# A change to a kernel

A Trainium2 kernel in Tile. Each change is traced through the code before it is run; then its result is given, and at the end why.

## The inputs

From the reference program:

~~~python
D_MODEL = 2048
BATCH = 1
SEQ = 512
DEPTH = 1
DEC_BATCH = 8
DEC_SEQ = 1
PAST_LEN = 2048
PAGE_SIZE = 128
D_MIX = D_MODEL
M_WIDTH = D_MIX // 2
M_HEADS = 4
M_DK = M_WIDTH // M_HEADS
M_CHUNK = 128
C_WIDTH = D_MIX // 4
CONV_K = 31
CONV_BUF = CONV_K - 1
A_WIDTH = D_MIX - M_WIDTH - C_WIDTH
HEAD_DIM = 64
A_HEADS = A_WIDTH // HEAD_DIM
KV_HEADS = 2
GROUP = A_HEADS // KV_HEADS
WINDOW = 128
A_BLOCK = WINDOW
ALPHA = (2 * DEPTH) ** 0.25
BETA = (8 * DEPTH) ** -0.25
LN_EPS = 1e-5
IN_SPLITS = (M_WIDTH, M_WIDTH, M_WIDTH, M_WIDTH, M_HEADS, M_HEADS, M_WIDTH,
             C_WIDTH, C_WIDTH, C_WIDTH,
             A_WIDTH, KV_HEADS * HEAD_DIM, KV_HEADS * HEAD_DIM, A_WIDTH)
D_IN = sum(IN_SPLITS)
kernel_name = 'hymba_mlstm_conformer_swa_decode_step'
_drawn_inputs = setup_inputs
def setup_inputs(seed: int = 0) -> dict:
    key = jax.random.key(seed)
    ks = jax.random.split(key, 24)
    nrm = jax.random.normal
    n_buf = min(WINDOW, PAST_LEN)
    return {
        'x_prompt': nrm(ks[0], (BATCH, SEQ, D_MODEL), jnp.float32),
        'x_sample': nrm(ks[1], (DEC_BATCH, DEC_SEQ, D_MODEL), jnp.float32),
        'state_C': 0.5 * nrm(ks[2], (DEPTH, DEC_BATCH, M_HEADS, M_DK, M_DK), jnp.float32),
        'state_n': 0.5 * nrm(ks[3], (DEPTH, DEC_BATCH, M_HEADS, M_DK), jnp.float32),
        'state_m': nrm(ks[4], (DEPTH, DEC_BATCH, M_HEADS), jnp.float32),
        'state_conv': 0.5 * nrm(ks[5], (DEPTH, DEC_BATCH, CONV_BUF, C_WIDTH), jnp.float32),
        'cache_k': nrm(ks[6], (DEPTH, DEC_BATCH, n_buf, KV_HEADS, HEAD_DIM), jnp.float32),
        'cache_v': nrm(ks[7], (DEPTH, DEC_BATCH, n_buf, KV_HEADS, HEAD_DIM), jnp.float32),
        'w_in': nrm(ks[8], (DEPTH, D_MODEL, D_IN), jnp.float32) * (D_MODEL ** -0.5),
        'w_out': nrm(ks[9], (DEPTH, D_MIX, D_MODEL), jnp.float32) * (D_MIX ** -0.5) * BETA,
        'b_igate': 0.1 * nrm(ks[10], (DEPTH, M_HEADS), jnp.float32),
        'b_fgate': 3.0 + 3.0 * jax.random.uniform(ks[11], (DEPTH, M_HEADS), jnp.float32),
        'm_norm_g': 1.0 + 0.1 * nrm(ks[12], (DEPTH, M_WIDTH), jnp.float32),
        'conv_w': nrm(ks[13], (DEPTH, CONV_K, C_WIDTH), jnp.float32) * (CONV_K ** -0.5),
        'conv_b': 0.02 * nrm(ks[14], (DEPTH, C_WIDTH), jnp.float32),
        'conv_ln_g': 1.0 + 0.1 * nrm(ks[15], (DEPTH, C_WIDTH), jnp.float32),
        'conv_ln_b': 0.02 * nrm(ks[16], (DEPTH, C_WIDTH), jnp.float32),
        'sinks': 0.5 * nrm(ks[17], (DEPTH, A_HEADS), jnp.float32),
        'ln_g': 1.0 + 0.1 * nrm(ks[18], (DEPTH, D_MODEL), jnp.float32),
        'ln_b': 0.02 * nrm(ks[19], (DEPTH, D_MODEL), jnp.float32),
    }
def setup_inputs(seed=0):
    import zlib
    import numpy as np
    out = dict(_drawn_inputs(seed))
    spreads = {}
    factors = {'m_norm_g': 5.036,
     'conv_b': 8.0,
     'conv_ln_g': 5.309,
     'conv_ln_b': 34.082,
     'sinks': 64.0,
     'ln_b': 2.932}
    for name, (base, spread) in spreads.items():
        noise = np.random.default_rng([zlib.crc32(name.encode()), seed]).standard_normal(out[name].shape)
        drawn = base * np.exp(spread * noise) if base else spread * noise
        out[name] = __import__('jax').numpy.asarray(drawn.astype(out[name].dtype))
    for name, factor in factors.items():
        out[name] = (out[name] * factor).astype(out[name].dtype)
    return out
~~~

## The kernel

This version passes the check below. Parts that the changes do not touch are left out, as marked.

~~~python
from contextlib import ExitStack
from itertools import chain
import concourse.bass as bass
import concourse.tile as tile
from concourse import mybir
from concourse.masks import make_identity
F32 = mybir.dt.float32
F32R = mybir.dt.float32r
AF = mybir.ActivationFunctionType
ALU = mybir.AluOpType
AX = mybir.AxisListType
P = 128
T = 512
NB = 8
TT = T + NB
HALF = TT // 2
NK = 16
NH = 4
DK = 256
CONVK = 31
EPS = 1e-5
# ... lines 22 to 28 stand in the diff
SAMPLE_W = 24
M_COST = 2.3
BUDGET2 = 1.6
MAN = {mybir.EngineType.PE, mybir.EngineType.DVE, mybir.EngineType.Activation}
# ... lines 33 to 40 stand in the diff
C_MG, C_CB, C_LG, C_LB, C_CW, C_SINK, C_BI, C_SM = 0, 8, 12, 16, 20, 144, 145, 146
C_N = 154
ORDER = [("ak", 0), ("av", 0)] + [("aq", _j) for _j in range(4)]
for _h in range(NH):
    ORDER += [(_n, 2 * _h + _e) for _n in ("mq", "mk", "mv") for _e in range(2)]
for _j in range(4):
    ORDER += [("cg", _j), ("cu", _j)]
ORDER += [("mo", _j) for _j in range(8)] + [("mz", _j) for _j in range(8)]
ORDER += [("az", _j) for _j in range(4)] + [("cz", _j) for _j in range(4)]
NE = len(ORDER)
TURNED = {(_i // 4, _i // 2 % 2, _i % 2): (_i - 1,) for _i in range(1, 9)}
TURNED.update({(3, 0, 1): (8, 9, 10, 11), (3, 1, 0): (12, 13, 14), (3, 1, 1): (15,)})
CONV0 = ORDER.index(("cg", 0))
KEPT = [(3, _k) for _k in range(1, 5)]
PIECES = []
for _q in range(3):
    for _k in range(8):
        PIECES.append((_q, _k))
        if (_q, _k) in EARLY:
            PIECES.append(KEPT[EARLY.index((_q, _k))])
PIECES += [(3, _k) for _k in (0, 5, 6, 7)]
def body(tc, ctx, A, O):
    nc = tc.nc
    V, S, G, PE, SP = nc.vector, nc.scalar, nc.gpsimd, nc.tensor, nc.sync
    const = ctx.enter_context(tc.tile_pool(name="const", bufs=1))
    res = ctx.enter_context(tc.tile_pool(name="res", bufs=1))
    wp = ctx.enter_context(tc.tile_pool(name="wp", bufs=3))
    work = ctx.enter_context(tc.tile_pool(name="work", bufs=1))
    psA = ctx.enter_context(tc.tile_pool(name="psA", bufs=3, space=bass.MemoryType.PSUM))
    psB = ctx.enter_context(tc.tile_pool(name="psB", bufs=5, space=bass.MemoryType.PSUM))
    dram = ctx.enter_context(tc.tile_pool(name="dram", bufs=1, space=bass.MemoryType.DRAM))
    uid = [0]
    def nm(s):
        uid[0] += 1
# ... lines 75 to 88 stand in the diff
    G.dma_start(out=cst, in_=A["cst"])
    sink = const.tile([P, 8], F32, name="sink")
    G.dma_start(out=sink, in_=A["sinks"].partition_broadcast(P))
    nsink = const.tile([P, 8], F32, name="nsink")
    V.tensor_scalar(out=nsink, in0=sink, scalar1=-1.0, scalar2=None, op0=ALU.mult)
    mhalf = const.tile([P, 1], F32, name="mhalf")
    V.memset(mhalf, -0.5)
    zrow = const.tile([NH, P], F32, name="zrow")
    V.memset(zrow, 0.0)
    mmask = const.tile([P, P], F32, name="mmask")
# ... lines 99 to 112 stand in the diff
    def merged(k):
        if MG[k // 2] is None:
            MG[k // 2] = big()[:, 0:2 * TT].rearrange("p (e t) -> p e t", e=2)
        return MG[k // 2][:, k % 2, :]
    def split(hi, lo, raw):
        S.copy(out=hi, in_=raw)
        V.tensor_tensor(out=lo, in0=raw, in1=hi.bitcast(F32), op=ALU.subtract)
    xh, xl = [None] * NK, [None] * NK
    def x_tile(tag, dt=F32R):
        return res.tile([P, TT], dt, tag=tag, bufs=NK, name=nm(tag))
    def x_slots(k):
        xh[k], xl[k] = x_tile("xh"), x_tile("xl")
    stream = [A["w_in"][e, hf] for hf in range(2) for e in range(2)]
    stream += [A["w_in"][e, hf] for e in range(2, NE) for hf in range(2)]
    stream += [A["w_out"][d, hf] for d in range(NK) for hf in range(2)]
    b2 = len(stream)
    stream += [A["w_out2"][q4, kp] for q4, kp in PIECES]
    kept = [b2 + i for i, pc in enumerate(PIECES) if pc in KEPT]
    raws, parts = {}, {}
# ... lines 132 to 144 stand in the diff
        while pos[1] < min(n, len(stream)):
# ... lines 146 to 161 stand in the diff
            pos[1] += 1
            w_load(i + 1 + ahead[0])
    def mm3(out, wh, wl, h, l, start, stop):
        PE.matmul(out, lhsT=wh, rhs=h, start=start, stop=False)
        PE.matmul(out, lhsT=wl, rhs=h, start=False, stop=False)
        PE.matmul(out, lhsT=wh, rhs=l, start=False, stop=stop)
    HS = (slice(0, HALF), slice(HALF, TT))
    def stats(dst, src):
        V.bn_stats(out=dst, in_=src)
    def rstd(out, var, rows):
        V.tensor_scalar(out=out, in0=var, scalar1=EPS, scalar2=None, op0=ALU.add)
        n = out.shape[-1]
# ... lines 174 to 180 stand in the diff
            Gp = ps[hf]
            S.copy(out=tmp[0:4, HS[hf]], in_=Gp[64:68, 0:HALF])
            S.copy(out=tmp[32:36, HS[hf]], in_=Gp[96:100, 0:HALF])
            V.scalar_tensor_tensor(out=ig[:, HS[hf]], in0=Gp[0:4, 0:HALF], scalar=cst[0:4, C_BI:C_BI + 1],
                                   in1=tmp[0:4, HS[hf]], op0=ALU.add, op1=ALU.add)
            V.scalar_tensor_tensor(out=z[:, HS[hf]], in0=Gp[32:36, 0:HALF], scalar=cst[32:36, C_BI:C_BI + 1],
                                   in1=tmp[32:36, HS[hf]], op0=ALU.add, op1=ALU.add)
        V.scalar_tensor_tensor(out=e, in0=z, scalar=-1.0, in1=z, op0=ALU.mult, op1=ALU.max)
        S.activation(out=e, in_=e, func=AF.Exp, scale=-1.0)
        S.activation(out=e, in_=e, func=AF.Ln, bias=1.0)
        lf = z
        V.scalar_tensor_tensor(out=lf, in0=z, scalar=0.0, in1=e, op0=ALU.min, op1=ALU.subtract)
        b = mid()[0:4, :]
        for c in range(4):
            cs = slice(c * P, (c + 1) * P)
            V.tensor_tensor_scan(out=b[:, cs], data0=lf[:, cs], data1=zrow, initial=0.0,
                                 op0=ALU.add, op1=ALU.add)
        V.tensor_copy(out=b[:, T:TT], in_=lf[:, T:TT])
        u = R[0:4, :]
        V.tensor_tensor(out=u, in0=ig, in1=b, op=ALU.subtract)
        sm = cst[0:4, C_SM:C_SM + NB]
        M = mid()[0:4, :]
        mc = tiny()[0:4, :]
        for c in range(4):
            cs = slice(c * P, (c + 1) * P)
            V.tensor_tensor_scan(out=M[:, cs], data0=u[:, cs], data1=u[:, cs],
                                 initial=0.0 if c == 0 else mc[:, c - 1:c], op0=ALU.max, op1=ALU.max)
            V.tensor_tensor(out=mc[:, c:c + 1], in0=b[:, (c + 1) * P - 1:(c + 1) * P],
                            in1=M[:, (c + 1) * P - 1:(c + 1) * P], op=ALU.add)
        V.tensor_tensor(out=M[:, T:TT], in0=sm, in1=u[:, T:TT], op=ALU.max)
        m = b
        V.tensor_tensor(out=m, in0=b, in1=M, op=ALU.add)
        SP.dma_start(out=O["mp"], in_=m[:, T - 1:T])
        SP.dma_start(out=O["ms"], in_=m[:, T:TT])
        S.activation(out=R[64:68, :], in_=m, func=AF.Exp, scale=-1.0)
        nM = ig
        V.tensor_scalar(out=nM, in0=M, scalar1=-1.0, scalar2=None, op0=ALU.mult)
        SP.dma_start(out=rowsD[0], in_=nM)
        sx = mc[:, 8:24]
        V.tensor_tensor(out=sx[:, 0:8], in0=sm, in1=M[:, T:TT], op=ALU.subtract)
        V.tensor_tensor(out=sx[:, 8:16], in0=u[:, T:TT], in1=M[:, T:TT], op=ALU.subtract)
        for c in range(4):
            cs = slice(c * P, (c + 1) * P)
            S.activation(out=R[32:36, cs], in_=M[:, cs], func=AF.Exp, scale=-1.0,
                         bias=0.0 if c == 0 else mc[:, c - 1:c])
            S.activation(out=R[96:100, cs], in_=u[:, cs], func=AF.Exp,
                         bias=nM[:, (c + 1) * P - 1:(c + 1) * P])
        S.activation(out=R[32:36, T:TT], in_=sx[:, 0:8], func=AF.Exp)
        S.activation(out=R[96:100, T:TT], in_=sx[:, 8:16], func=AF.Exp)
        SP.dma_start(out=rowsD[1], in_=R[32:36, :])
        SP.dma_start(out=rowsD[2], in_=R[96:100, :])
    def gates_flip():
        yield WAIT
        yield WAIT
# ... lines 235 to 240 stand in the diff
        V.tensor_copy(out=ST, in_=pt.rearrange("p (c g h) -> p c g h", c=4, g=4)[:, :, :, 0:NH])
        pt = bank()
        PE.transpose(out=pt[0:NB, 0:P], in_=R[:, T:TT], identity=ident)
        V.tensor_copy(out=SS, in_=pt[0:NB, 0:P].rearrange("p (g h) -> p g h", g=4)[:, :, 0:NH])
    cw = cst[:, C_CW:C_CW + 4 * CONVK].rearrange("p (j k) -> p j k", j=4)
    conv_ay = [None] * 4
    conv_sig = [None] * 4
    cstate = {}
    def conv_state():
        t = big()[:, 0:4 * NB * CONVK].rearrange("p (j b k) -> p j b k", j=4, b=NB)
        cstate["t"] = t
        for j in range(4):
            SP.dma_start(out=t[:, j, :, 0:CONVK - 1], in_=A["conv"][:, j])
    def post_cg(ps, j, hf):
        if hf == 0:
            conv_sig[j] = mid()
        S.activation(out=conv_sig[j][:, HS[hf]], in_=ps[:, 0:HALF], func=AF.Sigmoid)
    def post_cu(ps, j, hf):
        if hf == 0:
            conv_ay[j] = big()
            V.memset(conv_ay[j][:, 0:30], 0.0)
        V.tensor_tensor(out=conv_ay[j][:, 30 + hf * HALF:30 + (hf + 1) * HALF], in0=ps[:, 0:HALF],
                        in1=conv_sig[j][:, HS[hf]], op=ALU.mult)
    def conv_taps(j):
        t = conv_ay[j]
        cs = cstate["t"]
        y = t[:, 550:550 + TT]
        V.tensor_copy(out=cs[:, j, :, CONVK - 1], in_=t[:, 30 + T:30 + TT])
        SP.dma_start(out=O["convp"][:, j], in_=t[:, T:T + 30])
        SP.dma_start(out=O["convs"][:, j], in_=cs[:, j, :, 1:CONVK])
        cb = cst[:, C_CB + j:C_CB + j + 1]
        V.tensor_scalar(out=y[:, 0:T], in0=t[:, 0:T], scalar1=cw[:, j, 0:1], scalar2=cb,
                        op0=ALU.mult, op1=ALU.add)
        yield 0.4
        for k in range(1, CONVK):
            V.scalar_tensor_tensor(out=y[:, 0:T], in0=t[:, k:k + T], scalar=cw[:, j, k:k + 1], in1=y[:, 0:T],
                                   op0=ALU.mult, op1=ALU.add)
            yield TAP
        tmp = sml()[:, 0:NB * CONVK].rearrange("p (b k) -> p b k", b=NB)
        V.tensor_tensor(out=tmp, in0=cs[:, j],
                        in1=cw[:, j, :].unsqueeze(1).broadcast_to([P, NB, CONVK]), op=ALU.mult)
        V.tensor_reduce(out=y[:, T:TT], in_=tmp, axis=AX.X, op=ALU.add)
        V.tensor_scalar(out=y[:, T:TT], in0=y[:, T:TT], scalar1=cb, scalar2=None, op0=ALU.add)
        yield 0.8
    def conv_norm():
# ... lines 286 to 299 left out
        def bwd(c, yn):
            rows = P if c < 4 else NB
            cs = slice(c * P, c * P + rows)
# ... lines 303 to 306 left out
            for j in range(4):
                S.activation(out=merged(j)[:, cs], in_=pt[:, j * P:j * P + rows], func=AF.Silu,
                             scale=cst[:, C_LG + j:C_LG + j + 1], bias=cst[:, C_LB + j:C_LB + j + 1])
# ... lines 310 to 318 left out
    at = {}
# ... lines 320 to 343 left out
        S.copy(out=at["v"][:, HS[hf]], in_=ps[:, 0:HALF])
# ... lines 345 to 363 left out
        pt = bank()
# ... lines 365 to 374 left out
    def att_prompt():
        units = [(n, kv) for n in range(4) for kv in range(2)]
        hold = {}
        def scores(n, kv):
# ... lines 379 to 397 left out
            for g in range(4):
                S.activation(out=s[:, g, :], in_=s[:, g, :], func=AF.Exp, bias=nmx[:, g:g + 1],
                             accum_out=sm_[:, g:g + 1])
# ... lines 401 to 440 left out
    def att_sample():
        for _ in range(SAMPLE_W):
            yield WAIT
        kc = big()[:, 0:NB * 129].rearrange("p (b j) -> p b j", b=NB)
        SP.dma_start(out=kc[:, :, 0:P], in_=A["ck"])
        vc = big()[:, 0:NB * P].rearrange("p (b d) -> p b d", b=NB)
        SP.dma_start(out=vc, in_=A["cv"])
        V.tensor_copy(out=kc[:, :, P], in_=at["kl"][:, P:P + NB])
        SP.dma_start(out=O["ks"], in_=kc[:, :, 1:129])
        pt = bank()
        PE.transpose(out=pt[0:NB, 0:P], in_=at["v"][:, T:TT], identity=ident)
        vs = sml()
        S.copy(out=vs[0:NB, 0:P], in_=pt[0:NB, 0:P])
        SP.dma_start(out=O["vs"][0:P - 1], in_=vc[1:P])
        SP.dma_start(out=O["vs"][P - 1], in_=vs[0:NB, 0:P])
# ... lines 456 to 475 left out
        V.tensor_reduce(out=nmx, in_=sv, axis=AX.X, op=ALU.max)
        V.tensor_scalar(out=nmx, in0=nmx, scalar1=sk, scalar2=-1.0, op0=ALU.max, op1=ALU.mult)
        V.tensor_scalar(out=es, in0=nmx, scalar1=sk, scalar2=None, op0=ALU.add)
        S.activation(out=es, in_=es, func=AF.Exp)
        for q in range(2):
            S.activation(out=pv[:, q, :], in_=sv[:, q, :], func=AF.Exp, bias=nmx[:, q:q + 1],
                         accum_out=sm_[:, q:q + 1])
        V.tensor_tensor(out=sm_, in0=sm_, in1=es, op=ALU.add)
        V.reciprocal(out=sm_, in_=sm_)
# ... lines 485 to 489 left out
        pt = bank()
# ... lines 491 to 496 left out
        S.copy(out=pT[:, 0:512], in_=pt)
        yield WAIT
        po = bank()
        for b in range(NB):
            c0 = (b // 4) * P + 32 * (b % 4)
# ... lines 502 to 504 left out
        V.tensor_tensor(out=tv, in0=pT[:, 256:512].rearrange("p (b r) -> p b r", b=NB)[:, :, 0:8],
                        in1=at["v"][:, T:TT].unsqueeze(2).broadcast_to([P, NB, 8]), op=ALU.mult)
        V.tensor_tensor(out=tmp[:, 0:64], in0=po[:, 0:64], in1=tmp[:, 0:64], op=ALU.add)
        for kv in range(2):
            r = slice(kv * 64, kv * 64 + 64)
            tr = tmp[r, 0:64].rearrange("p (b k j) -> p k j b", b=NB, k=2)
            for j in range(4):
                V.tensor_copy(out=merged(4 + j)[r, T:TT], in_=tr[:, kv, j])
        yield 1.5
    hT = {}
    def post_m(ps, name, i, hf):
        h, e = i // 2, i % 2
        if e == 0 and hf == 0:
            hT[name, h] = big()[:, 0:2 * TT].rearrange("p (e t) -> p e t", e=2)
        S.mul(out=hT[name, h][:, e, HS[hf]], in_=ps[:, 0:HALF], mul=1.0 / 16.0 if name == "mk" else 1.0)
    def ln_head(num, den, em, rows, out):
        st = tiny()[0:rows]
        t, r, v = st[:, 0:1], st[:, 1:2], st[:, 10:11]
        V.tensor_scalar(out=t, in0=den, scalar1=-1.0, scalar2=em, op0=ALU.mult, op1=ALU.max)
        stats(st[:, 2:8], num)
        V.tensor_tensor(out=t, in0=den, in1=t, op=ALU.max)
        V.bn_aggr(out=st[:, 8:10], in_=st[:, 2:8])
        V.reciprocal(out=r, in_=t)
        yield 0.9
        V.tensor_scalar(out=v, in0=st[:, 9:10], scalar1=r, scalar2=r, op0=ALU.mult, op1=ALU.mult)
        rstd(v, v, rows)
        yield 0.4
        V.tensor_tensor(out=v, in0=v, in1=r, op=ALU.mult)
        hn = sml()[0:rows, 0:DK]
        V.tensor_scalar(out=hn, in0=num, scalar1=st[:, 8:9], scalar2=v, op0=ALU.subtract, op1=ALU.mult)
        out.append(hn)
        yield 0.6
    def hn_out(hn, h, c0, rows):
        pt = bank()
        for e in range(2):
            PE.transpose(out=pt[:, e * P:e * P + rows], in_=hn[:, e * P:(e + 1) * P], identity=ident[0:rows, 0:rows])
        for e in range(2):
            S.mul(out=merged(8 + 2 * h + e)[:, c0:c0 + rows], in_=pt[:, e * P:e * P + rows],
                  mul=cst[:, C_MG + 2 * h + e:C_MG + 2 * h + e + 1])
    NV = DK + 2
    one0 = const.tile([P, 3], F32, name="one0")
    V.memset(one0, 0.0)
# ... lines 547 to 560 stand in the diff
            for e in range(2):
                PE.transpose(out=pt[:, e * P:(e + 1) * P], in_=k[:, e, cs], identity=ident)
                PE.transpose(out=pt[:, DK + e * P:DK + (e + 1) * P], in_=v[:, e, cs], identity=ident)
            kg, ve = pair(), pair()
            sc = ST[:, c, 3, h:h + 1]
            S.mul(out=kg[0][:, 0:DK], in_=pt[:, 0:DK], mul=sc)
            S.copy(out=ve[0][:, 0:DK], in_=pt[:, DK:2 * DK])
            V.scalar_tensor_tensor(out=kg[1][:, 0:DK], in0=pt[:, 0:DK], scalar=sc, in1=kg[0][:, 0:DK].bitcast(F32),
                                   op0=ALU.mult, op1=ALU.subtract)
            V.tensor_tensor(out=ve[1][:, 0:DK], in0=pt[:, DK:2 * DK], in1=ve[0][:, 0:DK].bitcast(F32),
                            op=ALU.subtract)
            V.tensor_copy(out=ve[0][:, DK:NV], in_=one0[:, 0:2])
            V.tensor_copy(out=ve[1][:, DK:NV], in_=one0[:, 1:3])
            ss = bank()[:, 0:P]
            for e in range(2):
                PE.matmul(ss, lhsT=k[:, e, cs], rhs=q[:, e, cs], start=(e == 0), stop=(e == 1))
            w, raw = sml().bitcast(F32R), sml()[:, 0:P]
            w = w[:, 0:P], w[:, P:2 * P]
            S.activation(out=raw, in_=ml[:, c, :], func=AF.Exp, bias=ST[:, c, 0, h:h + 1])
            V.tensor_tensor(out=raw, in0=ss, in1=raw, op=ALU.mult)
# ... lines 581 to 611 stand in the diff
            num = back(c, *f)
            yield C_BACK
# ... lines 614 to 625 stand in the diff
        pt = bank()
        for e in range(2):
            PE.transpose(out=pt[0:NB, e * P:(e + 1) * P], in_=q[:, e, T:TT], identity=ident)
            PE.transpose(out=pt[0:NB, DK + e * P:DK + (e + 1) * P], in_=k[:, e, T:TT], identity=ident)
        qk = mid()[0:NB, 0:2 * DK]
        V.tensor_copy(out=qk, in_=pt[0:NB, :])
        SP.dma_start(out=qkD[h], in_=qk)
        gb = tiny()
        SP.dma_start(out=gb[:, 0:NB], in_=rowsD[1][h:h + 1, T:TT].partition_broadcast(P))
        SP.dma_start(out=gb[:, NB:2 * NB], in_=rowsD[2][h:h + 1, T:TT].partition_broadcast(P))
        n = sml()[0:NB, 0:DK]
        SP.dma_start(out=n, in_=A["n"][:, h])
        V.tensor_scalar(out=n, in0=n, scalar1=SS[:, 1, h:h + 1], scalar2=None, op0=ALU.mult)
        V.scalar_tensor_tensor(out=n, in0=qk[:, DK:2 * DK], scalar=SS[:, 3, h:h + 1], in1=n,
                               op0=ALU.mult, op1=ALU.add)
        SP.dma_start(out=O["ns"][:, h], in_=n)
        st = tiny()
        den = st[0:NB, 0:1]
        junk8 = sml()
        V.tensor_tensor(out=junk8[0:NB, 0:DK], in0=qk[:, 0:DK], in1=n, op=ALU.mult)
        V.tensor_reduce(out=den, in_=junk8[0:NB, 0:DK], axis=AX.X, op=ALU.add)
        gv = tiny()
        gvv = gv[:, 0:16].rearrange("p (e b) -> p e b", e=2)
        hc = gv[:, 16:32].rearrange("p (e b) -> p e b", e=2)
        V.tensor_tensor(out=gvv, in0=v[:, :, T:TT], in1=gb[:, NB:2 * NB].unsqueeze(1).broadcast_to([P, 2, NB]),
# ... lines 651 to 676 stand in the diff
        for e in range(2):
            PE.transpose(out=pt[0:NB, e * P:(e + 1) * P], in_=hc[:, e, :], identity=ident)
        hn = []
        yield from ln_head(pt[0:NB, 0:DK], den, SS[:, 2, h:h + 1], NB, hn)
        yield WAIT
        yield WAIT
        yield WAIT
        hn_out(hn[0], h, T, NB)
        yield 1.2
    def post_gate(ps, dst, func, hf):
        s = sml()[:, 0:HALF]
        S.activation(out=s, in_=ps[:, 0:HALF], func=func)
        V.tensor_tensor(out=dst[:, HS[hf]], in0=dst[:, HS[hf]], in1=s, op=ALU.mult)
    queue = []
    tick = [0]
    def step(q):
# ... lines 693 to 697 left out
        if y is WAIT:
# ... lines 699 to 702 left out
    def pump(budget):
# ... lines 704 to 706 left out
        while more:
            more = False
            for q in queue[:2]:
                if q[0] == ("m", 0) and any(p[0] == "att" for p in queue):
                    continue
                if q[0] == "conv" and q is not next(p for p in queue if p[0] == "conv"):
# ... lines 713 to 719 left out
    def submit(key, *gens):
        queue.append([key, chain(*gens), 0])
    wg = [big(F32R)[:, 0:8 * P].rearrange("p (k c) -> p k c", k=8) for _ in range(2)]
    def acc_bank():
        return psA.tile([P, 512], F32, tag="mm", name=nm("mm"))
    psg = [bank(), bank()]
    ps01 = [[acc_bank(), acc_bank()], [acc_bank(), bank()]]
    def first(e, k):
        wh, wl = parts[2 * (k // 8) + e]
        ks = slice((k % 8) * P, (k % 8 + 1) * P)
        for hf in range(2):
            mm3(ps01[e][hf][:, 0:HALF], wh[:, ks], wl[:, ks], xh[k][:, HS[hf]], xl[k][:, HS[hf]],
                k == 0, k == NK - 1)
    def first_gates(k):
        for x in (xh, xl):
            for hf in range(2):
                PE.matmul(psg[hf][:, 0:HALF], lhsT=wg[k // 8][:, k % 8, :], rhs=x[k][:, HS[hf]],
                          start=(k == 0 and x is xh), stop=(k == NK - 1 and x is xl))
    w01 = [w_tiles(e) for e in range(2)]
    pos[0] = pos[1] = 2
# ... lines 740 to 746 stand in the diff
                if e == 0:
                    SP.dma_start(out=xr, in_=A["xT"][k])
            for e in range(2):
                split(w01[e][1][:, c], w01[e][2][:, c], w01[e][0][:, c])
                parts[e] = w01[e][1:]
                if e == 0:
                    split(xh[k], xl[k], xr)
        else:
            SP.dma_start(out=xr, in_=A["xT"][k])
            split(xh[k], xl[k], xr)
        if k in (1, 8):
            wgr = big()[:, 0:512]
            SP.dma_start(out=wgr, in_=A["wg"][:, (k // 8) * 512:(k // 8 + 1) * 512])
            w_ = wg[k // 8]
            split(w_[:, :, 0:64], w_[:, :, 64:128], wgr.rearrange("p (k c) -> p k c", k=8))
# ... lines 762 to 787 left out
            yh[k], yl[k] = x_tile("xh"), x_tile("xl")
# ... lines 789 to 796 left out
        elif name in ("mz", "mo"):
# ... lines 798 to 811 left out
        elif name in ("mq", "mk", "mv"):
# ... lines 813 to 830 left out
    with tc.manual_schedule(engines=MAN):
        for e in range(2, NE):
# ... lines 833 to 837 left out
            for half in range(2):
                wh, wl = parts[2 * e + half]
# ... lines 840 to 856 left out
    lng, lnb = [big(), big()], [big(), big()]
    for i in range(2):
        for t, n in ((lng, "lng"), (lnb, "lnb")):
            SP.dma_start(out=t[i][:, 0:1024], in_=A[n][:, i * 1024:(i + 1) * 1024].partition_broadcast(P))
    def norm_out(tiles, sts, acc, n_st):
# ... lines 862 to 867 left out
        for a, (t0, rows) in enumerate(tiles):
            V.bn_aggr(out=mv[0:rows, 2 * a:2 * a + 2], in_=sts[a][0:rows, 0:6 * n_st])
        V.tensor_scalar(out=rs, in0=var, scalar1=EPS, scalar2=None, op0=ALU.add)
        G.tensor_tensor(out=rs, in0=rs, in1=mhalf.broadcast_to([P, na]) if na > 1 else mhalf, op=ALU.pow)
        V.scalar_tensor_tensor(out=nmr, in0=mean, scalar=-1.0, in1=rs, op0=ALU.mult, op1=ALU.mult)
        yield 1.0
        stores = []
        for q4 in range(4):
            qs = slice(q4 * 512, (q4 + 1) * 512)
            gs = slice((q4 % 2) * 512, (q4 % 2 + 1) * 512)
            for a, (t0, rows) in enumerate(tiles):
                y = acc(a, q4)
                g, b = lng[q4 // 2][0:rows, gs], lnb[q4 // 2][0:rows, gs]
                S.activation(out=y, in_=y, func=AF.Identity, scale=rs[0:rows, a:a + 1], bias=nmr[0:rows, a:a + 1])
                V.tensor_tensor(out=y, in0=y, in1=g, op=ALU.mult)
                G.tensor_tensor(out=y, in0=y, in1=b, op=ALU.add)
                dst = O["xp"][t0:t0 + rows, qs] if rows == P else O["xs"][:, qs]
                stores.append((dst, y))
                yield 1.3
                if len(stores) > 2:
                    o, y = stores.pop(0)
                    SP.dma_start(out=o, in_=y)
        for o, y in stores:
# ... lines 891 to 914 stand in the diff
            for a, (t0, rows) in enumerate(tiles):
                V.bn_stats(out=st0[a][0:rows, q4 * 6:q4 * 6 + 6], in_=acc0(a, q4))
    late = []
    b = 2 * NE
    for d in range(NK):
        w_split(b + 2)
        ps = acc_bank()
        for k in range(NK):
            wh, wl = parts[b + k // 8]
            ks = slice((k % 8) * P, (k % 8 + 1) * P)
            mm3(ps[:, 0:n], wh[:, ks], wl[:, ks], yh[k][:, c0:c0 + n], yl[k][:, c0:c0 + n], k == 0, k == NK - 1)
            if k == 7:
                w_split(b + 3)
                if len(late) > 1:
                    flip_out(*late.pop(0))
        w_split(b + 4)
        b += 2
        yT = sml()
        S.copy(out=yT[:, 0:n], in_=ps[:, 0:n])
        late.append((d, yT))
    r1 = [[x_tile(t, F32)[:, 0:512] for _ in range(4)] for t in ("xh", "xl")]
    for q4 in range(4):
        for a in range(2):
            SP.dma_start(out=r1[a][q4], in_=A["xp"][a * P:(a + 1) * P, q4 * 512:(q4 + 1) * 512])
    st1 = [tiny() for _ in range(2)]
    ipc = {pc: b2 + i for i, pc in enumerate(PIECES)}
    GS = [slice((q4 % 2) * 512, (q4 % 2 + 1) * 512) for q4 in range(4)]
    def ready(j):
        if j < 32:
            i = ipc[j // 8, j % 8] + 1
            while i in kept:
                i += 1
            w_split(i)
    def product(ps, a, q4, kp, cols=slice(0, 512)):
        wh, wl = parts[ipc[q4, kp]]
# ... lines 950 to 953 left out
    def residual(ps, a, q4, i, cols=slice(0, 512)):
        y = r1[a][q4][:, cols]
        V.scalar_tensor_tensor(out=y, in0=y, scalar=ALPHA, in1=ps[:, cols], op0=ALU.mult, op1=ALU.add)
        V.bn_stats(out=st1[a][:, i * 6:i * 6 + 6], in_=y)
    for q4 in range(3):
        ps = [acc_bank(), bank()]
        for kp in range(8):
# ... lines 961 to 973 left out
    halves = [slice(i * 256, (i + 1) * 256) for i in range(2)]
    ps, ps1 = acc_bank(), [acc_bank(), bank()]
    for kp in range(8):
        product(ps, 0, 3, kp)
        ready(26 + kp)
        if kp == 0:
            for i in range(2):
                product(ps1[i], 1, 3, kp, halves[i])
    residual(ps, 0, 3, 3)
    for _ in norm_out([(0, P)], [st1[0]], lambda _, q4: r1[0][q4], 4):
        pass
    y = r1[1]
    for i in range(2):
        for kp in range(1, 8):
            product(ps1[i], 1, 3, kp, halves[i])
# ... lines 989 to 991 left out
    V.bn_aggr(out=st[:, 30:32], in_=st[:, 0:30])
    rstd(rs, var, P)
    for q4 in (3, 2):
        V.scalar_tensor_tensor(out=y[q4], in0=y[q4], scalar=mean, in1=lng[q4 // 2][:, GS[q4]],
                               op0=ALU.subtract, op1=ALU.mult)
    V.scalar_tensor_tensor(out=nmr, in0=mean, scalar=-1.0, in1=rs, op0=ALU.mult, op1=ALU.mult)
    pools, rest = y[0][:, 0:POOLED], y[0][:, POOLED:512]
    for t in (pools, y[1], rest):
        S.activation(out=t, in_=t, func=AF.Identity, scale=rs, bias=nmr)
    for op, t in ((ALU.mult, lng[0]), (ALU.add, lnb[0])):
        G.tensor_tensor(out=pools, in0=pools, in1=t[:, 0:POOLED], op=op)
    for q4 in (3, 2):
        V.scalar_tensor_tensor(out=y[q4], in0=y[q4], scalar=rs, in1=lnb[q4 // 2][:, GS[q4]],
                               op0=ALU.mult, op1=ALU.add)
        SP.dma_start(out=O["xp"][P:2 * P, q4 * 512:(q4 + 1) * 512], in_=y[q4])
    for q4, t, c0 in ((1, y[1], 512), (0, rest, POOLED)):
        for op, gb in ((ALU.mult, lng[0]), (ALU.add, lnb[0])):
            V.tensor_tensor(out=t, in0=t, in1=gb[:, c0:(q4 + 1) * 512], op=op)
# ... lines 1010 to 1016 stand in the diff
            b_igate, b_fgate, m_norm_g, conv_w, conv_b, conv_ln_g, conv_ln_b, sinks, ln_g, ln_b):
    A = {}
    xp, xs = x_prompt[0], x_sample[:, 0, :]
    A["xp"], A["xs"] = xp, xs
    A["xT"] = np.concatenate([xp, xs], axis=0).transpose(1, 0).reshape(NK, P, TT)
    w = w_in[0]
    base = {"mq": 0, "mk": 1024, "mv": 2048, "mo": 3072, "mz": 4104, "cu": 5128, "cg": 5640, "cz": 6152,
            "aq": 6664, "ak": 7176, "av": 7304, "az": 7432}
    tiles = []
    for name, i in ORDER:
        o = base[name]
        if name in ("aq", "az"):
            tiles += [w[:, o + i * 64:o + i * 64 + 64], w[:, o + 256 + i * 64:o + 256 + i * 64 + 64]]
        else:
            tiles.append(w[:, o + i * P:o + (i + 1) * P])
    wt = np.concatenate(tiles, axis=1)
    A["w_in"] = wt.reshape(2, 8, P, NE, P).transpose(3, 0, 2, 1, 4).reshape(NE, 2, P, 8 * P)
    z28 = np.zeros((2048, 28), np.float32)
    wg = np.concatenate([w[:, 4096:4100], z28, w[:, 4100:4104], z28], axis=1)
    A["wg"] = wg.reshape(NK, P, 64).transpose(1, 0, 2).reshape(P, NK * 64)
# ... lines 1037 to 1040 left out
    rows.append(wo[1024:1536])
    wo = np.concatenate(rows, axis=0)
    A["w_out2"] = wo.reshape(8, 2, P, 4, 512).transpose(3, 0, 2, 1, 4).reshape(4, 8, P, 1024)
    A["w_out"] = wo.reshape(2, 8, P, NK, P).transpose(3, 0, 2, 1, 4).reshape(NK, 2, P, 8 * P)
    col = lambda a, n: a.reshape(n, P).transpose(1, 0)
    z24 = np.zeros((24, 1), np.float32)
    sk = np.concatenate([sinks.reshape(8, 1), z24] * 4, axis=0)
    zb = np.zeros((28, 1), np.float32)
    bi = np.concatenate([b_igate.reshape(4, 1), zb, b_fgate.reshape(4, 1), zb, np.zeros((64, 1), np.float32)], axis=0)
    sm = np.concatenate([state_m[0].transpose(1, 0), np.zeros((P - NH, NB), np.float32)], axis=0)
    cwt = conv_w[0].reshape(CONVK, 4, P).transpose(2, 1, 0).reshape(P, 4 * CONVK)
    A["cst"] = np.concatenate([col(m_norm_g, 8), col(conv_b, 4), col(conv_ln_g, 4), col(conv_ln_b, 4), cwt,
                               sk, bi, sm], axis=1)
    A["sinks"] = sinks.reshape(1, 8)
    A["conv"] = state_conv[0].reshape(NB, 30, 4, P).transpose(3, 2, 0, 1)
# ... lines 1056 to 1062 stand in the diff
    import numpy as np
    import concourse.bacc as bacc
    from concourse.bass_utils import run_bass_kernel_spmd
    arrs = _layout(np, **inputs)
    nc = bacc.Bacc("TRN2", target_bir_lowering=False, num_devices=1)
    A = {k: nc.dram_tensor(f"in_{k}", a.shape, mybir.dt.from_np(a.dtype), kind="ExternalInput").ap()
         for k, a in arrs.items()}
    O = {k: nc.dram_tensor(f"out_{k}", s, F32, kind="ExternalOutput").ap() for k, s in _OUTS.items()}
    with tile.TileContext(nc) as tc, ExitStack() as ctx:
        body(tc, ctx, A, O)
# ... lines 1073 to 1079 stand in the diff
        Cp[:, :, 0:DK].reshape(1, 1, NH, DK, DK),
        Cp[:, :, DK].reshape(1, 1, NH, DK),
        g["mp"].reshape(1, 1, NH),
        g["convp"].transpose(2, 1, 0).reshape(1, 1, 30, 512),
        g["kp"].transpose(1, 0).reshape(1, 1, P, 2, 64),
        g["vp"].transpose(1, 0).reshape(1, 1, P, 2, 64),
        Cs,
        g["ns"].reshape(1, NB, NH, DK),
        g["ms"].transpose(1, 0).reshape(1, NB, NH),
        g["convs"].transpose(2, 3, 1, 0).reshape(1, NB, 30, 512),
        g["ks"].transpose(1, 2, 0).reshape(1, NB, P, 2, 64),
        g["vs"].transpose(1, 0, 2).reshape(1, NB, P, 2, 64),
    )
~~~

## The check

Each version is built for the chip and then run in the instruction-level simulator with its race detector on. The run must end, and the outputs must be finite and agree with the reference within bounds. A version can fail by a data race, a semaphore race, a deadlock, NaN or inf, wrong values, a read of memory that it has not written, or a refusal by the build. The simulator fills memory that was never written with NaN and refuses most reads of bytes that still belong to an earlier tile. Tile gives a tile its slot at its first write; tiles of one tag take their slots in the order in which the code first writes them, while other ready work may be reordered; a deadlock over slots is found when the kernel is built. The race detector takes semaphore waits and drains, with what follows from them, as order. Queue order serves between TensorE's matmuls and transposes, except in the row-tile case below; on another engine it does not order a compute instruction's write after an earlier compute instruction's read, whatever the distance. It also counts as data races, when nothing orders them, two engines on one PSUM bank and 32-partition quadrant, reads included; two matmuls from different row tiles of one tiling mode into one bank and quadrant; and two Pool instructions in which different Q7 cores both read or both write the same 16 partitions, the cores being counted from each operand's start partition. A wait on an engine's compute instruction covers its earlier compute instructions. Most reads of SBUF or PSUM bytes last written under another tensor's name are refused, padding included.

## Change 1, to the kernel above

~~~diff
--- before.py
+++ after.py
@@ -22,7 +22,7 @@
 WAIT = object()
 POOLED = 320
 W_F = 2
-W_N = 3
+W_N = 2
 C_BACK = 1.2
 C_FRONT = 1.2
 ATT_W = 2
@@ -33,8 +33,12 @@
 EARLY = [(1, 3), (1, 6), (2, 1), (2, 4)]
 BUDGET = 1.8
 TAIL = 4
-NL = 16
-NS = 14
+WARM = 7
+NL = 14
+NRAW = 3
+NS = 17
+NM = 13
+AHEAD_C = 1
 TAP = 0.8
 ALPHA = 2.0 ** 0.25
 NEG = -1e30
@@ -75,14 +79,19 @@
         return f"{s}{uid[0]}"
     def big(dt=F32):
         return work.tile([P, 1072], dt, tag="L", bufs=NL, name=nm("L"))
-    def mid():
-        return work.tile([P, 520], F32, tag="M", bufs=8, name=nm("M"))
+    def mid(dt=F32):
+        return work.tile([P, 520], dt, tag="M", bufs=NM, name=nm("M"))
     def sml():
         return work.tile([P, 264], F32, tag="S", bufs=NS, name=nm("S"))
     def tiny():
         return work.tile([P, 40], F32, tag="T", bufs=8, name=nm("T"))
     def bank():
         return psB.tile([P, 512], F32, tag="bg", name=nm("bg"))
+    idle = sml()[:, 0:P]
+    V.memset(idle, 0.0)
+    pw = psA.tile([P, 512], F32, tag="mm", name="warm")
+    for _ in range(WARM):
+        PE.matmul(pw[:, 0:P], lhsT=idle, rhs=idle, start=True, stop=True)
     ident = const.tile([P, P], F32, name="ident")
     make_identity(nc, ident)
     cst = const.tile([P, C_N], F32, name="cst")
@@ -99,14 +108,12 @@
     G.memset(mmask, 0.0)
     G.affine_select(out=mmask, in_=mmask, pattern=[[1, P]], compare_op=ALU.is_ge, fill=NEG,
                     base=0, channel_multiplier=-1)
-    amask = const.tile([P, 2 * P], F32, name="amask")
+    amask = sml()[:, 0:2 * P]
     G.memset(amask, 0.0)
     G.affine_select(out=amask, in_=amask, pattern=[[1, 2 * P]], compare_op=ALU.is_ge, fill=NEG,
                     base=0, channel_multiplier=-1)
     G.affine_select(out=amask, in_=amask, pattern=[[-1, 2 * P]], compare_op=ALU.is_ge, fill=NEG,
                     base=P, channel_multiplier=1)
-    R = const.tile([P, TT], F32, name="R")
-    G.memset(R, 0.0)
     ST = const.tile([P, 4, 4, NH], F32, name="ST")
     SS = const.tile([NB, 4, NH], F32, name="SS")
     MG = [None] * 8
@@ -132,13 +139,13 @@
     pos = [0, 0]
     ahead = [0]
     def w_tiles(i):
-        return (wp.tile([P, 8 * P], F32, tag="wraw", bufs=3, name=nm("wr")),
+        return (wp.tile([P, 8 * P], F32, tag="wraw", bufs=NRAW, name=nm("wr")),
                 wp.tile([P, 8 * P], F32R, tag="whi", bufs=3, name=nm("wh")),
                 wp.tile([P, 8 * P], F32R, tag="wlo", bufs=3, name=nm("wl")))
     def w_load(n):
         while pos[0] < min(n, len(stream)):
             i = pos[0]
-            raws[i] = wp.tile([P, 8 * P], F32, tag="wraw", bufs=3, name=nm("wr"))
+            raws[i] = wp.tile([P, 8 * P], F32, tag="wraw", bufs=NRAW, name=nm("wr"))
             SP.dma_start(out=raws[i], in_=stream[i])
             pos[0] += 1
     def w_split(n):
@@ -146,16 +153,16 @@
             i = pos[1]
             w_load(i + 1)
             raw = raws.pop(i)
-            if i in kept and kept.index(i) < 2:
-                parts[i] = [[x_tile(t)[:, 0:512] for _ in range(2)] for t in ("xh", "xl")]
+            if i in kept:
+                if kept.index(i) < 2:
+                    parts[i] = [[x_tile(t)[:, 0:512] for _ in range(2)] for t in ("xh", "xl")]
+                else:
+                    parts[i] = [[mid(F32R)[:, 0:512] for _ in range(2)] for _ in range(2)]
                 for kk in range(2):
                     split(parts[i][0][kk], parts[i][1][kk], raw[:, kk * 512:(kk + 1) * 512])
             else:
-                if i in kept:
-                    parts[i] = big(F32R)[:, 0:8 * P], big(F32R)[:, 0:8 * P]
-                else:
-                    parts[i] = (wp.tile([P, 8 * P], F32R, tag="whi", bufs=3, name=nm("wh")),
-                                wp.tile([P, 8 * P], F32R, tag="wlo", bufs=3, name=nm("wl")))
+                parts[i] = (wp.tile([P, 8 * P], F32R, tag="whi", bufs=3, name=nm("wh")),
+                            wp.tile([P, 8 * P], F32R, tag="wlo", bufs=3, name=nm("wl")))
                 split(*parts[i], raw)
                 if i >= b2:
                     parts[i] = [[t[:, kk * 512:(kk + 1) * 512] for kk in range(2)] for t in parts[i]]
@@ -174,7 +181,11 @@
         G.tensor_tensor(out=out, in0=out, in1=mhalf[:rows].broadcast_to([rows, n]) if n > 1 else mhalf[:rows],
                         op=ALU.pow)
     rowsD = [dram.tile([NH, TT], F32, name=f"rowsD{i}") for i in range(3)]
+    gate_rows = []
     def gates(ps):
+        R = mid()
+        gate_rows.append(R)
+        G.memset(R, 0.0)
         tmp, ig, z, e = mid(), mid(), mid(), mid()
         ig, z, e = ig[0:4, :], z[0:4, :], e[0:4, :]
         for hf in range(2):
@@ -235,6 +246,7 @@
         yield WAIT
         yield WAIT
         yield WAIT
+        R = gate_rows.pop()
         pt = bank()
         for c in range(4):
             PE.transpose(out=pt[:, c * P:(c + 1) * P], in_=R[:, c * P:(c + 1) * P], identity=ident)
@@ -547,14 +559,17 @@
     V.memset(one0[:, 0:1], 1.0)
     def pair():
         return tuple(sml().bitcast(F32R) for _ in range(2))
+    def flat(t, n):
+        return t[:, 0:n].rearrange("p (d e) -> p d e", d=2)
     def m_prompt(h):
         q, k, v = hT["mq", h], hT["mk", h], hT["mv", h]
         nMb, w0b = mid(), mid()
         SP.dma_start(out=nMb, in_=rowsD[0][h:h + 1, :].partition_broadcast(P))
         SP.dma_start(out=w0b, in_=rowsD[1][h:h + 1, :].partition_broadcast(P))
         ml = nMb[:, 0:T].rearrange("p (c t) -> p c t", c=4)
-        V.tensor_tensor(out=ml, in0=ml, in1=mmask.unsqueeze(1).broadcast_to([P, 4, P]), op=ALU.add)
-        C = mid()[:, 0:514].rearrange("p (d e) -> p d e", d=2)
+        G.tensor_tensor(out=ml, in0=ml, in1=mmask.unsqueeze(1).broadcast_to([P, 4, P]), op=ALU.add)
+        C = flat(mid(), 2 * NV)
+        Cr = [None, None]
         def front(c):
             cs = slice(c * P, (c + 1) * P)
             pt = bank()
@@ -581,31 +596,38 @@
             split(*w, raw)
             qw = None
             if c > 0:
-                qw = sml()[:, 0:2 * P].rearrange("p (e t) -> p e t", e=2)
-                V.tensor_tensor(out=qw, in0=q[:, :, cs], in1=w0b[:, cs].unsqueeze(1).broadcast_to([P, 2, P]),
+                raw = flat(sml(), 2 * P)
+                G.tensor_tensor(out=raw, in0=q[:, :, cs], in1=w0b[:, cs].unsqueeze(1).broadcast_to([P, 2, P]),
                                 op=ALU.mult)
+                qw = [flat(t, 2 * P) for t in pair()]
+                split(*qw, raw)
             return kg, ve, w, qw
         def back(c, kg, ve, w, qw):
             num = bank()
             mm3(num[:, 0:NV], *w, ve[0][:, 0:NV], ve[1][:, 0:NV], True, c == 0)
             if c > 0:
                 for d in range(2):
-                    PE.matmul(num[:, 0:DK + 1], lhsT=qw[:, d, :], rhs=C[:, d, :], start=False, stop=(d == 1))
+                    mm3(num[:, 0:NV], qw[0][:, d, :], qw[1][:, d, :], Cr[0][:, d, :], Cr[1][:, d, :],
+                        False, d == 1)
             for d in range(2):
                 cp = bank()
                 ds = slice(d * P, (d + 1) * P)
                 mm3(cp[:, 0:NV], kg[0][:, ds], kg[1][:, ds], ve[0][:, 0:NV], ve[1][:, 0:NV], True, True)
-                cp = cp[:, 0:DK + 1]
+                cp = cp[:, 0:NV]
                 if c == 0:
                     V.tensor_copy(out=C[:, d, :], in_=cp)
                 else:
                     V.scalar_tensor_tensor(out=C[:, d, :], in0=C[:, d, :], scalar=w0b[:, (c + 1) * P - 1:(c + 1) * P],
                                            in1=cp, op0=ALU.mult, op1=ALU.add)
+            if c < 3:
+                Cr[:] = [flat(mid().bitcast(F32R), 2 * NV) for _ in range(2)]
+                split(*Cr, C)
             return num
         yield 0.7
         yield WAIT
         f = front(0)
         yield 0.6
+        hn = []
         for c in range(4):
             for _ in range(W_F):
                 yield WAIT
@@ -614,12 +636,13 @@
             if c < 3:
                 f = front(c + 1)
                 yield C_FRONT
-            hn = []
+            if hn:
+                hn_out(hn.pop(), h, (c - 1) * P, P)
             yield from ln_head(num[:, 0:DK], num[:, DK:DK + 1], ST[:, c, 2, h:h + 1], P, hn)
-            for _ in range(W_N):
-                yield WAIT
-            hn_out(hn[0], h, c * P, P)
-        SP.dma_start(out=O["Cp"][h], in_=C)
+        for _ in range(W_N):
+            yield WAIT
+        hn_out(hn.pop(), h, 3 * P, P)
+        SP.dma_start(out=O["Cp"][h], in_=C[:, :, 0:DK + 1])
     qkD = [dram.tile([NB, 2 * DK], F32, name=f"qkD{h}") for h in range(NH)]
     def m_sample(h):
         q, k, v = hT["mq", h], hT["mk", h], hT["mv", h]
@@ -651,26 +674,32 @@
                         op=ALU.mult)
         yield 1.5
         yield WAIT
-        for bp in range(4):
-            c = big()[:, 0:1024].rearrange("p (b e d) -> p b e d", b=2, e=2)
-            SP.dma_start(out=c, in_=A["C"][h, bp])
-            qkb = big()[:, 0:1024].rearrange("p (b d) -> p b d", b=2)
-            SP.dma_start(out=qkb, in_=qkD[h][2 * bp:2 * bp + 2, :].partition_broadcast(P))
-            for bb in range(2):
-                b = 2 * bp + bb
-                S.mul(out=c[:, bb], in_=c[:, bb], mul=gb[:, b:b + 1])
-                for e in range(2):
-                    V.scalar_tensor_tensor(out=c[:, bb, e, :], in0=qkb[:, bb, DK:2 * DK], scalar=gvv[:, e, b:b + 1],
-                                           in1=c[:, bb, e, :], op0=ALU.mult, op1=ALU.add)
-                    junk = sml()[:, 0:DK]
-                    V.tensor_tensor_reduce(out=junk, in0=c[:, bb, e, :], in1=qkb[:, bb, 0:DK], scale=1.0, scalar=0.0,
-                                           op0=ALU.mult, op1=ALU.add, accum_out=hc[:, e, b:b + 1])
-                if bp > 0 and bb == 0:
-                    SP.dma_start(out=O["Cs"][h, bp - 1], in_=last)
-                yield 1.5
+        def load(b):
+            c, qkb = mid()[:, 0:2 * DK], mid()[:, 0:2 * DK]
+            SP.dma_start(out=c, in_=A["C"][h, b])
+            SP.dma_start(out=qkb, in_=qkD[h][b:b + 1, :].partition_broadcast(P))
+            return c, qkb
+        held = [load(b) for b in range(AHEAD_C)]
+        last = None
+        for b in range(NB):
+            yield WAIT
+            if b + AHEAD_C < NB:
+                held.append(load(b + AHEAD_C))
+            c, qkb = held.pop(0)
+            S.mul(out=c, in_=c, mul=gb[:, b:b + 1])
+            for e in range(2):
+                ce = c[:, e * DK:(e + 1) * DK]
+                V.scalar_tensor_tensor(out=ce, in0=qkb[:, DK:2 * DK], scalar=gvv[:, e, b:b + 1],
+                                       in1=ce, op0=ALU.mult, op1=ALU.add)
+                junk = sml()[:, 0:DK]
+                V.tensor_tensor_reduce(out=junk, in0=ce, in1=qkb[:, 0:DK], scale=1.0, scalar=0.0,
+                                       op0=ALU.mult, op1=ALU.add, accum_out=hc[:, e, b:b + 1])
+            if last is not None:
+                SP.dma_start(out=O["Cs"][h, b - 1], in_=last)
             last = c
-        yield WAIT
-        SP.dma_start(out=O["Cs"][h, 3], in_=last)
+            yield 1.5
+        yield WAIT
+        SP.dma_start(out=O["Cs"][h, NB - 1], in_=last)
         yield WAIT
         yield WAIT
         pt = bank()
@@ -740,7 +769,20 @@
     for k in range(NK):
         x_slots(k)
         xr = mid()
-        if k < 8 and k % 2 == 0:
+        if k == 0:
+            ws = [(0, slice(0, P)), (0, slice(P, 2 * P)), (1, slice(0, 2 * P))]
+            for i, (e, c) in enumerate(ws):
+                SP.dma_start(out=w01[e][0][:, c], in_=stream[e][:, c])
+                if i == 0:
+                    for d in HS:
+                        SP.dma_start(out=xr[:, d], in_=A["xT"][0][:, d])
+            for i, (e, c) in enumerate(ws):
+                split(w01[e][1][:, c], w01[e][2][:, c], w01[e][0][:, c])
+                parts[e] = w01[e][1:]
+                if i == 0:
+                    for d in HS:
+                        split(xh[0][:, d], xl[0][:, d], xr[:, d])
+        elif k < 8 and k % 2 == 0:
             c = slice(k * P, (k + 2) * P)
             for e in range(2):
                 SP.dma_start(out=w01[e][0][:, c], in_=stream[e][:, c])
@@ -891,24 +933,24 @@
             SP.dma_start(out=o, in_=y)
     c0, n = 256, 264
     tiles = [(c0, P), (c0 + P, P), (T, NB)]
-    rr = [big()[:, 0:1024].rearrange("p (a d) -> p a d", a=2) for _ in range(4)]
+    rr = [[mid()[:, 0:512] for _ in range(4)] for _ in range(2)]
     for q4 in range(4):
-        SP.dma_start(out=rr[q4], in_=A["xp"][c0:c0 + 2 * P, q4 * 512:(q4 + 1) * 512].rearrange(
-            "(a p) d -> p a d", a=2))
+        for a in range(2):
+            SP.dma_start(out=rr[a][q4], in_=A["xp"][c0 + a * P:c0 + (a + 1) * P, q4 * 512:(q4 + 1) * 512])
     r8 = [mid()[0:NB, 0:512] for _ in range(4)]
     for q4 in range(4):
         SP.dma_start(out=r8[q4], in_=A["xs"][:, q4 * 512:(q4 + 1) * 512])
     def acc0(a, q4):
-        return rr[q4][:, a, :] if a < 2 else r8[q4]
+        return rr[a][q4] if a < 2 else r8[q4]
     st0 = [tiny() for _ in tiles]
     def flip_out(d, yT):
         pt = bank()
         for a, (t0, rows) in enumerate(tiles):
             PE.transpose(out=pt[0:rows, a * P:a * P + P], in_=yT[:, t0 - c0:t0 - c0 + rows], identity=ident)
         q4, dc = d // 4, slice((d % 4) * P, (d % 4 + 1) * P)
-        V.scalar_tensor_tensor(out=rr[q4][:, :, dc], in0=rr[q4][:, :, dc], scalar=ALPHA,
-                               in1=pt[:, 0:2 * P].rearrange("p (a d) -> p a d", a=2),
-                               op0=ALU.mult, op1=ALU.add)
+        for a in range(2):
+            V.scalar_tensor_tensor(out=rr[a][q4][:, dc], in0=rr[a][q4][:, dc], scalar=ALPHA,
+                                   in1=pt[:, a * P:(a + 1) * P], op0=ALU.mult, op1=ALU.add)
         V.scalar_tensor_tensor(out=r8[q4][:, dc], in0=r8[q4][:, dc], scalar=ALPHA,
                                in1=pt[0:NB, 2 * P:3 * P], op0=ALU.mult, op1=ALU.add)
         if d % 4 == 3:
@@ -1010,7 +1052,7 @@
         SP.dma_start(out=O["xp"][P:2 * P, q4 * 512:(q4 + 1) * 512], in_=y[q4])
 _OUTS = {
     "xp": (T, 2048), "xs": (NB, 2048), "Cp": (NH, P, 2, 257), "mp": (NH, 1), "convp": (P, 4, 30),
-    "kp": (P, P), "vp": (P, P), "Cs": (NH, 4, P, 2, 2, 256), "ns": (NB, NH, DK), "ms": (NH, NB),
+    "kp": (P, P), "vp": (P, P), "Cs": (NH, NB, P, 2 * DK), "ns": (NB, NH, DK), "ms": (NH, NB),
     "convs": (P, 4, NB, 30), "ks": (P, NB, P), "vs": (P, NB, P),
 }
 def _layout(np, x_prompt, x_sample, state_C, state_n, state_m, state_conv, cache_k, cache_v, w_in, w_out,
@@ -1056,7 +1098,7 @@
     A["ck"] = cache_k[0].reshape(NB, P, P).transpose(2, 0, 1)
     A["cv"] = cache_v[0].reshape(NB, P, P).transpose(1, 0, 2)
     A["n"] = state_n[0]
-    A["C"] = state_C[0].reshape(4, 2, NH, DK, 2, P).transpose(2, 0, 5, 1, 4, 3)
+    A["C"] = state_C[0].reshape(NB, NH, DK, 2, P).transpose(1, 0, 4, 3, 2).reshape(NH, NB, P, 2 * DK)
     A["lng"], A["lnb"] = ln_g.reshape(1, 2048), ln_b.reshape(1, 2048)
     return {k: np.ascontiguousarray(v) for k, v in A.items()}
 def kernel(**inputs):
@@ -1073,7 +1115,7 @@
     r = run_bass_kernel_spmd(nc, [{f"in_{k}": a for k, a in arrs.items()}], core_ids=[0]).results[0]
     g = {k: r[f"out_{k}"] for k in _OUTS}
     Cp = g["Cp"].transpose(0, 2, 1, 3).reshape(NH, DK, DK + 1)
-    Cs = g["Cs"].transpose(1, 3, 0, 5, 4, 2).reshape(1, NB, NH, DK, DK)
+    Cs = g["Cs"].reshape(NH, NB, P, 2, DK).transpose(1, 0, 4, 3, 2).reshape(1, NB, NH, DK, DK)
     return (
         g["xp"].reshape(1, T, 2048),
         g["xs"].reshape(NB, 1, 2048),
~~~

### Trace

1. The hunks in order.
- `W_N` 3 to 2.
- `WARM`, `NL` 14, `NRAW` 3, `NS` 17, `NM` 13 and `AHEAD_C` 1 are set.
- `mid` takes a dtype. `idle` is a tile of tag S, and seven warm matmuls go into a psA bank.
- `amask` moves to tag S, and const `R` goes.
- `wraw` is named by `NRAW`. Kept pieces 2 and 3 move from L to four M tiles each.
- `R` becomes an M tile inside `gates`, passed by `gate_rows`.
- `m_prompt`: Pool adds the mask, `C` is 516 wide, `Cr` and `qw` are hi/lo pairs, and `hn_out` is deferred.
- `m_sample`: one batch row at a time, in M tiles.
- k = 0 load is split. `rr` becomes eight M tiles. `Cs` and `C` layouts change.

2. Space. Bytes per partition: L 14*4288 = 60032; M 13*2080 = 27040; S 17*1056 = 17952; T 8*160 = 1280; wp 9*4096 = 36864; xh and xl 32*2080 = 66560. Visible const, padded to 32: ident 512, cst 640, sink, nsink and mhalf 96, zrow 512, mmask 512, ST 256, SS 64, one0 32, giving 2624. The sum is 212352. The Trainium skill's page "SBUF — State Buffer" gives about 208 KiB usable, 212992. That leaves a few hundred bytes. A further const tile in a left-out line could matter, but the printed tiles fit.

3. Warm-up. `V.memset(idle, 0.0)` covers exactly the 128 columns read. `pw` takes one of three psA slots, and nothing reads it. `ps01` needs three acc banks, and the first writer to the reused slot is TensorE, after the warm matmuls. No later instruction holds `pw`.

4. `R`. Is every byte of the transposes written under this tile's name? `G.memset(R, 0.0)` covers [128, 520] before `u = R[0:4, :]` and the rows at 32, 64 and 96. `gates_flip` pops after its WAITs, and the printed `R` uses all sit in these two functions. In `gates`, R, tmp, ig, z, e, b and M make 7 of 13 slots. The call sites are left out, but the flip already needed the gates to come first.

5. k = 0. Columns 0:P and P:2P of tile 0 and 0:2P of tile 1 are loaded; k = 2 begins at 2P, so there is no hole. `HS` is 0:260 and 260:520, so x is whole. `x_slots(0)` runs first. `parts[e]` is set for both e. For k = 1 the last branch loads x as before.

6. `front` and `back` shapes. `C` is [P, 2, 258], 516 of 520. `cp[:, 0:NV]` is 258 wide. Column 257 is kg times (0 + 0), so it is finite zero. At c = 0, `tensor_copy` writes all of C, and then `split(*Cr, C)` writes both pairs in full. At c = 1, `num` opens with start=True on 0:258, two `mm3` add with start False, and d = 1 ends the group. At c = 3, `Cr` is not refreshed and is not needed. Should `Cr` carry the state before or after the update? `back(c)` reads the old pair in its num matmuls, then replaces it after the C update. That is the same state the old fp32 matmul saw. One bank holds 512 fp32, and 258 fits.

7. Pool operands. `ml`, `mmask`, `q` and `w0b` are all SBUF and start at partition 0, so each Q7 core stays on its own 16 partitions. PSUM is not touched. `raw` is written 256 wide, then read by `split` on ScalarE and VectorE. All crossings are between tiles whose dependencies the framework tracks.

8. Deferred `hn_out`. Trip c = 0: `hn` is empty; `ln_head` appends chunk 0. c = 1: `hn.pop()` goes to column 0. c = 3: chunk 2 goes to 256. After the loop chunk 3 goes to 384. All four are written once. `num` stays live over the `hn_out` bank: one num for each of two generators plus short-lived banks, within 5.

9. S slots, the likeliest cycle. Across a yield one prompt generator holds kg 2, ve 2, w 1, qw 2 and hn 1 = 8. Inside `front(c + 1)` it holds 5, then `raw`, then qw 2, plus the old hn: 9. With `queue[:2]` two such generators reach 8 + 9 = 17, which equals `NS`. `post_gate` adds one to 16 at a yield, also 17. Does `amask` add an eighteenth? `if q[0] == ("m", 0) and any(p[0] == "att" ...)` keeps head 0 back while attention is queued, though parts of `pump` are left out. `m_sample` holds fewer. The count closes exactly, on the printed lines.

10. M slots in the middle. `m_sample` at trip b = 0 has c0, qkb0, c1 and qkb1. At b = 3 it has c2 as `last`, c3, qkb3, c4 and qkb4: 5. At b = 7 no load is issued: 3. `m_prompt` has nMb, w0b, C and Cr 2: 5. The pair makes 10, with one `conv_sig` 11, under 13. The attention and convolution mids are left out.

11. M slots at the end. `rr` 8 and `r8` 4 are 12 of 13. Kept index 2, piece (3,3), follows (2,1) in the stream and wants 4 slots; index 3, after (2,4), wants 4 more. So at least 3 must come free for the first piece and 7 for both. `norm_out` over three tiles yields 1 + 12 times and stores as it goes. One step per kp from q4 = 0 would end by step 14 of 16. The driving lines 961 to 973 are left out, so this stays an open risk, not a finding. The two kept pieces in M are read through `parts[ipc[q4, kp]]` as [hi pair, lo pair], the same nesting as the x-slot pieces.

12. L slots. `NL` loses 2, while `m_sample` gave up its c/qkb pairs, `rr` its four and kept pieces their four. The rest cannot be summed, since several users are left out.

13. `m_sample` values. Input is (h, b, p, e, d) from `transpose(1, 0, 4, 3, 2)`, flattened so that `c[:, e * DK:(e + 1) * DK]` is half e. Output (h, b, p, e, d) transposed (1, 0, 4, 3, 2) is (b, h, d, e, p), which merges to the old result. Stores: at b = 1 row 0, at b = 7 row 6, after the loop row 7. The broadcast `qkD[h][b:b + 1, :]` has the form of `rowsD[0][h:h + 1, :]`. `hc` gets all 16 columns.

14. `rr`. Row blocks c0 + a*128 match `acc0`; `flip_out` uses pt columns a*P, the same values as the combined form. `bn_stats` takes a [P, 512] tile.

15. Weighing. No wrong index, unwritten byte or illegal operand was found. The riskiest new access is the S demand of two prompt heads with the `qw` pair, closed by `NS = 17` against 8 + 9. Next is the M reuse by kept pieces, which hangs on unseen lines, and a space margin of a few hundred bytes. A slot deadlock is the foremost alternative; the forecast is a pass.

Verdict before the run: it passes the check (chance of passing: 75 in 100).

### Result

The version passed the check.

## Why change 1 passed

A near version deadlocked:

~~~text
DeadlockException: Deadlock detected!
Tile L1270_10013 (needed by I-10017, InstDMACopy from kernel.py::938) is waiting for a slot of tag 'L' of pool 'work' (bufs=14); all of that tag's slots are held by L1205_9538, L1210_9574, L1212_9604, L1217_9638, L1219_9666, L1224_9702, L1226_9732, L1231_9766, L1264_10003, L1265_10004, L1266_10005, L1267_10006, L1268_10011, L1269_10012.
Tile bg1416_11093 (needed by I-11094, InstMatmult from kernel.py::949) is waiting for a slot of tag 'bg' of pool 'psB' (bufs=5); all of that tag's slots are held by bg1371_10745, bg1380_10814, bg1389_10883, bg1398_10952, bg1407_11024.
[cut]
~~~

From that version to this one (the hunks that bear on the fault; 2 others are left out):

~~~diff
--- before.py
+++ after.py
@@ -154,14 +154,14 @@
             w_load(i + 1)
             raw = raws.pop(i)
-            if i in kept and kept.index(i) < 2:
-                parts[i] = [[x_tile(t)[:, 0:512] for _ in range(2)] for t in ("xh", "xl")]
+            if i in kept:
+                if kept.index(i) < 2:
+                    parts[i] = [[x_tile(t)[:, 0:512] for _ in range(2)] for t in ("xh", "xl")]
+                else:
+                    parts[i] = [[mid(F32R)[:, 0:512] for _ in range(2)] for _ in range(2)]
                 for kk in range(2):
                     split(parts[i][0][kk], parts[i][1][kk], raw[:, kk * 512:(kk + 1) * 512])
             else:
-                if i in kept:
-                    parts[i] = big(F32R)[:, 0:8 * P], big(F32R)[:, 0:8 * P]
-                else:
-                    parts[i] = (wp.tile([P, 8 * P], F32R, tag="whi", bufs=3, name=nm("wh")),
-                                wp.tile([P, 8 * P], F32R, tag="wlo", bufs=3, name=nm("wl")))
+                parts[i] = (wp.tile([P, 8 * P], F32R, tag="whi", bufs=3, name=nm("wh")),
+                            wp.tile([P, 8 * P], F32R, tag="wlo", bufs=3, name=nm("wl")))
                 split(*parts[i], raw)
                 if i >= b2:
@@ -934,13 +934,13 @@
     c0, n = 256, 264
     tiles = [(c0, P), (c0 + P, P), (T, NB)]
-    rr = [big()[:, 0:1024].rearrange("p (a d) -> p a d", a=2) for _ in range(4)]
+    rr = [[mid()[:, 0:512] for _ in range(4)] for _ in range(2)]
     for q4 in range(4):
-        SP.dma_start(out=rr[q4], in_=A["xp"][c0:c0 + 2 * P, q4 * 512:(q4 + 1) * 512].rearrange(
-            "(a p) d -> p a d", a=2))
+        for a in range(2):
+            SP.dma_start(out=rr[a][q4], in_=A["xp"][c0 + a * P:c0 + (a + 1) * P, q4 * 512:(q4 + 1) * 512])
     r8 = [mid()[0:NB, 0:512] for _ in range(4)]
     for q4 in range(4):
         SP.dma_start(out=r8[q4], in_=A["xs"][:, q4 * 512:(q4 + 1) * 512])
     def acc0(a, q4):
-        return rr[q4][:, a, :] if a < 2 else r8[q4]
+        return rr[a][q4] if a < 2 else r8[q4]
     st0 = [tiny() for _ in tiles]
     def flip_out(d, yT):
~~~

The place where it could most easily break is tag L, cut by `NL = 14`. In the near version the message names fourteen L tiles as holders. Four of them, L1264 to L1267, were allocated consecutively just before the tail; they are likely `lng, lnb = [big(), big()], [big(), big()]`. L1270 is wanted by the `InstDMACopy` of line 938, which the hunk header places at the near version's load of `rr[q4]`; L1268 and L1269, allocated just before it, are the first two tiles of that `rr` and L1270 is the third. The remaining eight are older. The printed lines do not show which tiles they are; the message shows only that they were not yet released.

Here `rr = [[mid()[:, 0:512] for _ in range(4)] for _ in range(2)]` takes those tiles from tag M, and the later kept pieces use `mid(F32R)`. At the tail L then asks for only the four norm tiles beyond those eight, 12 of 14. Tag M carries `rr` 8 and `r8` 4, 12 of `NM = 13`, and the kept pieces reuse them as `norm_out` stores.

The five held `bg` banks fit the same cause: `flip_out` transposes into `bank()`, but for d = 8 to 11 its `scalar_tensor_tensor` needs `rr[2]`, the tile that waits for a slot, and from d = 12 on `rr[3]`, the tile after it, so those banks are not freed. The rule, that a tile waits for a free slot of its tag, comes from the message.

On a chip. No chip run of this version is shown, and a pass in the simulator leaves that open.

The trace in hindsight. The forecast was right. Step 12 touched the deciding place: it noted that `rr` and the kept pieces left L, but gave no count of the tail. With the eight older holders in the message, `lng` and `lnb` make 12 of 14, where four `rr` tiles would have made 16.

Step 9 counts correctly on the printed lines: two heads at 8 with the one tile of `post_gate` give 17, and `front` has no yield inside it, so in code order `post_gate` never falls within it.

Step 11 rested on left-out lines; the pass settles that the M slots free in time. The pass also settles the space margin of step 2 and the S demand for this build.

To carry over. When a change lowers a tag's `bufs`, count the long-lived tiles of that tag at the kernel's tail, where residual and norm tiles join those still being read, and recount the tag that receives the moved tiles.
